# A change to a kernel

A Trainium2 kernel in Tile. Each change is traced through the code before it is run; then its result is given, and at the end why.

## The inputs

From the reference program:

~~~python
D_MODEL = 1024
BATCH = 1
SEQ = 128
DEPTH = 2
DEC_BATCH = 1
DEC_SEQ = 256
PAST_LEN = 128
GRID_W = 64
ROPE_BASE = 10000.0
CONV_W = 512
CONV_K = 31
DIFF_HEADS = 4
DIFF_HD = 64
DIFF_W = DIFF_HEADS * 2 * DIFF_HD
MLA_HEADS = 8
MLA_NOPE = 64
MLA_ROPE = 32
MLA_QK = MLA_NOPE + MLA_ROPE
MLA_V = 64
MLA_Q_RANK = 384
MLA_KV_RANK = 256
MLA_W = MLA_HEADS * MLA_V
N_BRANCH = 3
D_FF = 4 * D_MODEL
IN_COLS = 2 * CONV_W + 3 * DIFF_W + MLA_Q_RANK + MLA_KV_RANK + MLA_ROPE + N_BRANCH * D_MODEL
Q_BLOCK = 128
EPS = 1e-6
kernel_name = 'hybrid_diffusion_conformer_diffattn_mla_step'
_first_inputs = setup_inputs
_narrow_inputs = setup_inputs
~~~

The reference program's inputs, by name, type and shape:

~~~text
x_prompt: float32 [1, 128, 1024]
x_sample: float32 [1, 256, 1024]
cache_diff_k: float32 [1, 2, 128, 4, 128]
cache_diff_v: float32 [1, 2, 128, 4, 128]
cache_mla_ckv: float32 [1, 2, 128, 256]
cache_mla_kpe: float32 [1, 2, 128, 32]
c: float32 [1, 1024]
c_ctx: float32 [1024]
mod_w: float32 [2, 1024, 6144]
mod_b: float32 [2, 6144]
norm1_g: float32 [2, 1024]
w_in: float32 [2, 1024, 6304]
conv_dw: float32 [2, 31, 512]
conv_b: float32 [2, 512]
conv_norm_g: float32 [2, 512]
w_conv_out: float32 [2, 512, 1024]
diff_q_norm: float32 [2, 64]
diff_k_norm: float32 [2, 64]
diff_lambda: float32 [2, 4, 64]
diff_subln: float32 [2, 128]
w_diff_out: float32 [2, 512, 1024]
mla_q_a_norm: float32 [2, 384]
mla_kv_a_norm: float32 [2, 256]
w_uq: float32 [2, 384, 768]
w_ukv: float32 [2, 256, 1024]
mla_q_norm: float32 [2, 96]
mla_k_norm: float32 [2, 96]
w_mla_out: float32 [2, 512, 1024]
w_out: float32 [2, 1024, 1024]
norm2_g: float32 [2, 1024]
w_up: float32 [2, 1024, 4096]
w_down: float32 [2, 4096, 1024]
~~~

## The kernel

This version passes the check below. Parts that the changes do not touch are left out, as marked.

~~~python
import math
from contextlib import ExitStack
import numpy as np
import concourse.bacc as bacc
import concourse.bass as bass
import concourse.tile as tile
from concourse import mybir
from concourse.bass_utils import run_bass_kernel_spmd
from concourse.masks import make_identity
F32 = mybir.dt.float32
F32R = mybir.dt.float32r
I32 = mybir.dt.int32
BF16 = mybir.dt.bfloat16
AF = mybir.ActivationFunctionType
ALU = mybir.AluOpType
AX = mybir.AxisListType
PSUM = bass.MemoryType.PSUM
P = 128
D = 1024
KD = 8
L = 2
NP = 128
NS = 256
T = NP + NS
NT = 3
NK = 512
CB = 4
CK = 31
PAD = 15
UW = PAD + NP + PAD + NS + PAD
ZW = UW - 2 * PAD
ZSEG = ((0, 0, NP), (NP + PAD, NP, NS))
ZTOK = (0, NP + PAD, 2 * NP + PAD)
DH = 4
MH = 8
FB = 32
EPS = 1e-6
GRID_W = 64
SEGS = ((0, NP, 0), (NP, T, 1))
PV = {}
# ... lines 41 to 45 left out
PVW = _o
ROW = {}
# ... lines 48 to 51 left out
ROWW = _o
RT = {"dc": (0, 64), "dsn": (64, 128), "mc": (128, 160), "msn": (160, 192)}
RTW = 192
AB = 3
MODS = ((0, 1, 8, 8), (2, 2, 1, 4), (3, 1, 8, 8))
def weight_pieces():
    out = []
    def add(key, name, l, nkb, cols, per):
        for i, k0 in enumerate(range(0, nkb, per)):
            out.append(((l, *key, i), name, l, range(k0, min(k0 + per, nkb)), cols))
    def r(a, n):
        return list(range(a, a + n))
    def mod(l, s):
        for p in range(MODS[s][3]):
            a = MODS[s][0] * D + MODS[s][1] * p * P
            add(("mod", s, p), "mod_w", l, KD, r(a, P) + r(a + MODS[s][2] * P, P), 4)
    mod(0, 0)
    for l in range(L):
        for i in range(1 if l == 0 else AB):
# ... lines 71 to 88 left out
        if l == 0:
            mod(0, 2)
            mod(0, 1)
        for i in range(4):
            add(("g", 0, i), "w_in", l, KD, r(3232 + 256 * i, 256), 4)
# ... lines 94 to 96 left out
        for f in range(2):
            for i in range(8):
                add(("up", f, i), "w_up", l, KD, r(2048 * f + 256 * i, 256), 4)
            for i in range(4):
                for j, k0 in enumerate(range(16 * f, 16 * f + 16, 4)):
                    out.append(((l, "dn", f, i, j), "w_down", l, range(k0, k0 + 4), r(256 * i, 256)))
    return out
PIECES = weight_pieces()
WOFF = {}
_o = 0
for _k, _n, _l, _kb, _c in PIECES:
    WOFF[_k] = (_o, len(_kb), len(_c))
    _o += P * len(_kb) * len(_c)
WLEN = _o
PIECE = 1024
W = {"rm": 9, "rx": 8.5, "c0": 3.5, "c1": 2, "qh": 2, "mh": 5.5, "qT": 12.5, "kT": 20, "s0": 3.5, "s": 4.5, "t": 3, "od": 9, "mq": 7.5, "mk": 11.5, "ms": 7.5, "mt": 0.5, "ma": 2, "bc": 11}
ENGINES = {mybir.EngineType.PE, mybir.EngineType.Activation, mybir.EngineType.DVE}
SLOT = {"ot": 848, "z": 400, "tmp": 400, "tmpA": 400, "x": 512}
AHEAD = 400
SLOTS = {"h": 16, "z": 5, "ot": 1, "o": 12, "cq": 10, "G": 15, "tmp": 4, "tmpA": 3, "e": 3, "eT": 2, "x": 16}
PBANKS = {"mm": 3, "sc": 2, "tw": 1, "ta": 1, "av": 1}
TE = T + 2
class Body:
    def __init__(self, ctx, tc, t):
        self.tc, self.nc, self.t = tc, tc.nc, t
        self.V, self.A, self.E = self.nc.vector, self.nc.scalar, self.nc.tensor
        self.ctx = ctx
        self.n = 0
        self.todo, self.flags = [], set()
        self.cp = ctx.enter_context(tc.tile_pool(name="cp", bufs=1))
        self.wp = ctx.enter_context(tc.tile_pool(name="wp", bufs=1))
        self.hp = ctx.enter_context(tc.tile_pool(name="hp", bufs=1))
        self.dp = ctx.enter_context(tc.tile_pool(name="dp", bufs=1, space=bass.MemoryType.DRAM))
        self.ps = ctx.enter_context(tc.tile_pool(name="ps", bufs=1, space=PSUM))
    def nm(self, s):
        self.n += 1
        return f"{s}_{self.n}"
    def tl(self, pool, shape, tag, bufs=1, dt=F32):
        return pool.tile(shape, dt, tag=tag, name=self.nm(tag), bufs=bufs)
    def slot(self, tag, w=T, dt=F32):
        t = (self.xp if tag == "x" else self.hp).tile([P, SLOT.get(tag, T)], dt, tag=tag, name=self.nm(tag), bufs=SLOTS[tag])
        return t[:, :w]
    def psum(self, tag):
        return self.ps.tile([P, 512], F32, tag=tag, name=self.nm(tag),
                            bufs=PBANKS[tag])
    def raw(self, key, pool=None):
        off, nk, nc_ = WOFF[key]
        w = self.tl(pool or self.wp, [P, PIECE], "wr", 8 if pool else 4)
        with self.tc.high_priority(AHEAD):
            self.nc.sync.dma_start(
                out=w[:, : nk * nc_],
                in_=self.t["wts"][off : off + P * nk * nc_].rearrange("(p n) -> p n", p=P),
            )
        return w, nk, nc_
    def piece(self, key):
        return self.split(self.raw(key))
    def split(self, raw):
        w, nk, nc_ = raw
        n = nk * nc_
        hi = self.tl(self.wp, [P, PIECE], "wh", 4, F32R)
        lo = self.tl(self.wp, [P, PIECE], "wl", 3, F32R)
        with self.tc.high_priority(AHEAD):
            self.A.copy(hi[:, :n], w[:, :n])
            self.V.tensor_tensor(lo[:, :n], w[:, :n], hi[:, :n].bitcast(F32), ALU.subtract)
        return (hi[:, :n].rearrange("p (k c) -> p k c", k=nk),
                lo[:, :n].rearrange("p (k c) -> p k c", k=nk))
    def passes(self, ps, ah, al, bh, bl, start, stop):
        self.E.matmul(ps, ah, bh, start=start, stop=False)
        self.E.matmul(ps, ah, bl, start=False, stop=False)
        self.E.matmul(ps, al, bh, start=False, stop=stop)
    def fm(self, pss, keys, act, n=T, first=True, last=True):
        k0, nk = 0, len(act)
        for key in keys:
            hi, lo = self.piece(key)
            kn = hi.shape[1]
            for j, k in ((j, k) for j in range(len(pss)) for k in range(kn)):
                c = slice(j * P, j * P + P)
                ah, al = act[k0 + k]
                self.passes(pss[j][:, :n], hi[:, k, c], lo[:, k, c], ah, al, first and k0 + k == 0, last and k0 + k == nk - 1)
                yield 1
            k0 += kn
    def fm2(self, pss, keys, act, n=T):
        m = len(keys[0])
        per = len(act) // m
        for i in range(m):
            for ps, key in zip(pss, keys):
                yield from self.fm(ps, [key[i]], act[per * i : per * i + per], n, first=i == 0, last=i == m - 1)
    def tm(self, pss, n, keys, acts):
        k0, nk = 0, len(acts[0])
        for key in keys:
            hi, lo = self.piece(key)
            kn = hi.shape[1]
            for ps, act in zip(pss, acts):
                for k in range(kn):
                    ah, al = act[k0 + k]
                    self.passes(ps[:, :n], ah, al, hi[:, k, :], lo[:, k, :], k0 + k == 0, k0 + k == nk - 1)
                    yield n / T
            k0 += kn
    def after(self, n, f):
        self.todo.append([n, f])
    def tick(self, w):
        for e in self.todo:
            e[0] -= w
        while self.todo and self.todo[0][0] <= 0:
            self.todo.pop(0)[1]()
    def weave(self, main, *sides):
        st = [[g, 0, None] for g in sides]
        def step(e):
            if e[2] and e[2] not in self.flags:
                return False
            d = next(e[0], StopIteration)
            if d is StopIteration:
                st.remove(e)
            else:
                e[2] = d if isinstance(d, str) else None
                e[1] = 0 if e[2] else e[1] + d
            return True
        for w in main:
            if isinstance(w, str):
                while w not in self.flags:
                    assert any([step(e) for e in list(st)]), (w, [e[2] for e in st])
                continue
            self.tick(w)
            for e in list(st):
# ... lines 221 to 228 left out
    def finish(g):
        try:
            while True:
                next(g)
        except StopIteration as e:
            return e.value
    @staticmethod
    def tok(act, tt):
        s = slice(tt * P, tt * P + P)
        return [(h[:, s], l[:, s]) for h, l in act]
    def rsqrt(self, v, n):
        V = self.V
# ... lines 241 to 244 left out
        V.tensor_scalar(h, v.bitcast(I32), 1, None, op0=ALU.logical_shift_right)
# ... lines 246 to 255 left out
    def rstd_bc(self, acc, toks, ahead=0):
        V = self.V
        st = self.psum("tw")
        for i, o in enumerate(toks):
            self.E.matmul(st[:, i : i + 1], acc[:, o : o + P], self.ones[:, :1], start=True, stop=True)
        v = self.tl(self.hp, [P, 4], "nwv", 2)
        dg = self.slot("tmp")
        with self.tc.high_priority(ahead):
            V.tensor_scalar(v[:, :NT], st[:, :NT], EPS, None, op0=ALU.add)
            y = self.rsqrt(v[:, :NT], NT)
            for i in range(NT):
                self.link = V.tensor_scalar(dg[:, i * P : (i + 1) * P], self.ident, y[:, i : i + 1], None,
                                            op0=ALU.mult)
        yield W["bc"]
        bc = self.psum("tw")
        self.E.matmul(bc[:, :T], self.ones, dg, start=True, stop=True)
        yield 1
        return bc
    def square_acc(self, acc, src, scale, first, w=T, tag="tmp"):
        if first:
            self.A.activation(acc[:, :w], src, AF.Square, scale=scale)
        else:
            s = self.slot(tag, ZW)
            self.A.activation(s[:, :w], src, AF.Square, scale=scale)
            self.V.tensor_tensor(acc[:, :w], acc[:, :w], s[:, :w], ALU.add)
    def hl(self, tag="h", w=T):
        return self.slot(tag, w, F32R), self.slot(tag, w, F32R)
    @staticmethod
    def mod_cols(s, p):
        a, d = MODS[s][0] * KD + MODS[s][1] * p, MODS[s][2]
        return slice(a, a + d + 1, d)
    def mod_unit(self, l, s, p, pool=None):
        V, E = self.V, self.E
        ps = self.psum("mm" if pool is None or p % 2 else "av")
        for h in range(2):
            w, _, n = self.raw((l, "mod", s, p, h), pool)
            for j in range(4):
                E.matmul(ps[32 * j : 32 * j + 32, :256], self.cond[:, 4 * h + j, :], w[:, j * 256 : j * 256 + 256],
                         start=h == 0, stop=h == 1, tile_position=(0, 32 * j))
        m = self.tl(pool, [P, 256], "m", 5) if pool else self.slot("tmpA", 256)
        self.A.copy(m, ps[:, :256])
        def rest():
            pt = self.psum("tw")
            for i in range(2):
                E.transpose(pt[:, i * P : i * P + P], m[:, i * P : i * P + P], self.ident)
            t = self.tl(self.cp, [P, 2, 2], "modt", 2)
            V.tensor_reduce(t, pt[:, : 2 * P].rearrange("p (i j c) -> p i c j", i=2, j=4)[:, :, 0:2, :], AX.X, ALU.add)
            b = self.mod_cols(s, p)
            o = PV["modb"][0]
            V.tensor_tensor(self.modT[l][:, b, :], t, self.pv[l][:, o + b.start : o + b.stop : b.step]
                            .unsqueeze(2).to_broadcast([P, 2, 2]), ALU.add)
        if pool:
            return rest
        self.after(4, rest)
    def mod_block(self, l, b):
        V = self.V
        w = self.tl(self.xp, [P, D], "wm", 2)
        with self.tc.high_priority(AHEAD):
            self.nc.sync.dma_start(out=w, in_=self.t["modwT"][l, b * P : b * P + P, :])
        for c in range(2):
            j = self.slot("ot", 512).bitcast(BF16)
            V.scalar_tensor_tensor(j, w, 0.5, self.srow[:, c, :], ALU.mult, ALU.mult,
                                   accum_out=self.modT[l][:, b, c : c + 1])
        V.tensor_scalar(self.modT[l][:, b, :], self.modT[l][:, b, :],
                        self.pv[l][:, PV["modb"][0] + b : PV["modb"][0] + b + 1], None, op0=ALU.add)
    def scale_vec(self, l, blk, gname):
        a = self.tl(self.cp, [P, KD, 2], "scv", 2)
        g = self.pv[l][:, PV[gname][0] : PV[gname][1]]
        self.V.scalar_tensor_tensor(a, self.modT[l][:, blk : blk + KD, :], 1.0,
                                    g.unsqueeze(2).to_broadcast([P, KD, 2]), ALU.add, ALU.mult)
        return a
    def norm_consts(self, l, gname, sh, sc):
        self.na = self.scale_vec(l, sc, gname)
        self.nb = self.modT[l][:, sh : sh + KD, :]
    def ahead(self, b):
        V, A = self.V, self.A
        t = self.slot("tmp", TE)
        for s, e, c in SEGS:
            V.tensor_scalar(t[:, s:e], self.x[b][:, s:e], self.na[:, b, c : c + 1], None, op0=ALU.mult)
        V.tensor_copy(t[:, T:TE], self.nb[:, b, :])
        hi, lo = self.hl("x", TE)
        A.copy(hi, t)
        V.tensor_tensor(lo, t, hi.bitcast(F32), ALU.subtract)
        return hi, lo
    def norm_block(self, b, bc):
        g = self.norm_steps(b, bc)
        next(g)
        return next(g)
    def norm_steps(self, b, bc):
        hi, lo = self.hl()
        t = self.slot("tmpA")
        for s, e, c in SEGS:
            self.V.scalar_tensor_tensor(t[:, s:e], self.x[b][:, s:e], self.na[:, b, c : c + 1],
                                        bc[:, s:e], ALU.mult, ALU.mult)
            self.A.activation(hi[:, s:e], t[:, s:e], AF.Identity, bias=self.nb[:, b, c : c + 1], scale=1.0)
        yield
        for s, e, c in SEGS:
            self.V.scalar_tensor_tensor(lo[:, s:e], t[:, s:e], self.nb[:, b, c : c + 1], hi[:, s:e].bitcast(F32),
                                        ALU.add, ALU.subtract)
        yield hi, lo
    def rstd_sb(self, r, n):
        self.flags.discard("rstd")
        yield n
        bc = yield from self.rstd_bc(self.acc, (0, P, 2 * P), AHEAD)
        with self.tc.high_priority(AHEAD):
            self.A.copy(r, bc[:, :T])
        self.flags.add("rstd")
    def g_tile(self):
        return self.slot("G")
    def residual(self, l, ps, b, gate, ahead, sq):
        x = self.x[b]
        for s, e, c in SEGS:
            self.V.scalar_tensor_tensor(x[:, s:e], ps[:, s:e], self.modT[l][:, gate + b, c : c + 1],
                                        x[:, s:e], ALU.mult, ALU.add)
        if ahead:
            self.ah.append(self.ahead(b))
        if sq:
            if b == 0:
                self.acc = self.slot("z", ZW)
            self.square_acc(self.acc, x, 1.0 / 32.0, b == 0)
    def setup(self):
        nc, t, V = self.nc, self.t, self.V
        sp = ExitStack()
        self.sp = sp.enter_context(self.tc.tile_pool(name="sp", bufs=1))
        self.sp_close = sp.close
        craw = self.tl(self.cp, [P, KD, 2], "craw")
        self.cond = self.tl(self.cp, [P, KD, 32], "cond")
        th = self.tl(self.cp, [P, KD, 2], "cth")
        with self.tc.high_priority(1 << 16):
            nc.scalar.dma_start(out=craw, in_=t["cond"])
            V.memset(self.cond, 0.0)
            self.A.activation(th, craw, AF.Tanh, scale=0.5)
            V.tensor_scalar(th, th, 0.5, 0.5, op0=ALU.mult, op1=ALU.add)
            V.tensor_tensor(self.cond[:, :, 0:2], th, craw, ALU.mult)
        self.pv, self.modT = [], []
        for l in range(L):
            pv = self.tl(self.cp, [P, PVW], f"pv{l}")
            if l == 0:
                nc.gpsimd.dma_start(out=pv, in_=t["pv"][l])
            self.pv.append(pv)
            self.modT.append(self.tl(self.cp, [P, 48, 2], f"modT{l}"))
        self.x = [self.slot("G") for _ in range(KD)]
        self.xd = self.dp.tile([P, KD, T], F32, name="xd")
        self.ident = self.tl(self.cp, [P, P], "ident")
        make_identity(nc, self.ident)
# ... lines 401 to 405 left out
    def cond_rows(self):
        self.srow = self.tl(self.xp, [P, 2, D], "srow")
        self.nc.gpsimd.dma_start(out=self.srow, in_=self.t["condrow"].partition_broadcast(P))
        for c in range(2):
            for i in range(0, D, 256):
                th = self.slot("tmp", 256)
                v = self.srow[:, c, i : i + 256]
                self.A.activation(th, v, AF.Tanh, scale=0.5)
                self.V.scalar_tensor_tensor(v, th, 1.0, v, ALU.add, ALU.mult)
    def load_row(self, l, queue):
        self.rowt = self.tl(self.cp, [P, ROWW], "row")
        queue.dma_start(out=self.rowt, in_=self.t["row"][l].partition_broadcast(P))
    def consts(self):
        q = self.nc.sync
        q.dma_start(out=self.rt, in_=self.t["rope"])
        self.load_row(0, q)
        q.dma_start(out=self.pv[1], in_=self.t["pv"][1])
    def layer_consts(self, l):
        V, nc = self.V, self.nc
        row = self.rowt
        def r(n):
            return row[:, ROW[n][0] : ROW[n][1]]
# ... lines 428 to 452 left out
        self.neglam = self.tl(self.cp, [P, 1], "neglam")
        V.tensor_tensor(self.neglam, s[:, 1:2], s[:, 0:1], ALU.subtract)
        V.tensor_scalar(self.neglam, self.neglam, -li, None, op0=ALU.add)
        self.sub = self.tl(self.cp, [P, 1], "sub")
# ... lines 457 to 464 left out
    def rope(self, x, tab, n, w):
        V = self.V
        cg, sg = tab
        q = w // 4
        def half(a, k):
            return a.rearrange("p n (a h j) -> p n a h j", a=2, h=2)[:, :, :, k, :]
        for i in range(2):
            tm = self.slot("tmp", n * w).rearrange("p (n w) -> p n w", n=n)
            for h in range(2):
                V.tensor_tensor(half(tm, h), half(x[:, i], 1 - h),
# ... lines 475 to 477 left out
            V.tensor_tensor(x[:, i], x[:, i], tm, ALU.add)
    def sumsq(self, dst, src, scale, n, d, tag="tmp"):
        s = self.slot(tag, ZW)[:, : n * d].rearrange("p (n d) -> p n d", d=d)
        self.A.activation(s, src, AF.Square, scale=scale)
        self.V.tensor_reduce(dst, s, AX.X, ALU.add)
    def qkv(self, l, h, c):
        V, A, t = self.V, self.A, self.t
# ... lines 485 to 489 left out
        for i in range(3):
# ... lines 491 to 500 left out
            for tt, ps in enumerate(pss):
                if i == 2:
                    A.copy(v[:, tt, :], ps[:, :256])
                    if e:
                        V.tensor_copy(self.pe[:, tt, :], ps[:, 256:288])
                    continue
                A.copy(xs[:, tt, :], ps[:, :256])
                self.sumsq(ss[:, 4 * tt : 4 * tt + 4], xs[:, tt, :].rearrange("p (n d) -> p n d", d=64), 0.125, 4, 64)
            if i == 2:
                self.nc.scalar.dma_start(out=t["nv"][l][:, cs], in_=v[:, 0, :])
                self.flags.add(f"v{c}")
                continue
            V.tensor_scalar(ss, ss, EPS, None, op0=ALU.add)
            y = self.rsqrt(ss, NT * 4)
# ... lines 515 to 528 left out
    def qkv_T(self, l, c):
        A, E = self.A, self.E
        d = self.d[c]
        for i in range(2):
# ... lines 533 to 540 left out
            for hh in range(2):
# ... lines 542 to 544 left out
                if i == 0:
                    a, b = PV["dq"]
                    A.activation(dst[:, hh, 0:P], pt[:, 0:P], AF.Identity, scale=self.pv[l][:, a:b])
                    A.copy(dst[:, hh, P:T], pt[:, P:T])
                else:
                    A.copy(dst[:, hh, 0:T], pt[:, :T])
                yield W["qh"]
        self.flags.add(f"kT{c}")
    def cproj(self, l, h):
        V, A = self.V, self.A
        self.accq = self.slot("z", ZW)
        self.acck = self.slot("z", ZW)
        self.cq, self.hold = [], []
        for i in range(3):
            pss = [self.psum("mm") for _ in range(2 if i < 2 else 1)]
            yield from self.fm(pss, [(l, "c", i, k) for k in range(len(pss))], h)
            for j, ps in enumerate(pss):
                b = 2 * i + j
                if b < 3:
                    hi = self.slot("cq", T, F32R)
                    lo = self.slot("cq", T, F32R)
                    g = self.pv[l][:, PV["qa"][0] + b : PV["qa"][0] + b + 1]
                    A.activation(hi, ps[:, :T], AF.Identity, scale=g)
                    V.scalar_tensor_tensor(lo, ps[:, :T], g, hi.bitcast(F32), ALU.mult, ALU.subtract)
                    self.cq.append((hi, lo))
                    self.square_acc(self.accq, ps[:, :T], 384 ** -0.5, b == 0)
                else:
                    x = self.slot("z")
                    A.copy(x, ps[:, :T])
                    self.hold.append(x)
                    self.square_acc(self.acck, x, 1.0 / 16.0, b == 3)
        self.flags.add("c")
    def cproj_norms(self, l):
        V, A, E, t = self.V, self.A, self.E, self.t
# ... lines 579 to 581 left out
        for i in range(NT):
            E.matmul(st[:, i : i + 1], self.accq[:, i * P : i * P + P], self.ones[:, :1], start=True, stop=True)
        self.cqe = self.tl(self.ap, [P, NT], "cqe", 1)
        V.tensor_scalar(self.cqe, st[:, :NT], EPS, EPS, op0=ALU.add, op1=ALU.mult)
        self.flags.add("cqe")
        yield W["c1"]
        bc = yield from self.rstd_bc(self.acck, (0, P, 2 * P))
        cc = self.slot("tmp", 256).rearrange("p (b t) -> p b t", b=2)
        self.nc.sync.dma_start(out=cc, in_=t["cckvT"][l])
        ch = self.tl(self.ap, [P, 2, P], "cch", 1, F32R)
        cl = self.tl(self.ap, [P, 2, P], "ccl", 1, F32R)
        A.copy(ch, cc)
        V.tensor_tensor(cl, cc, ch.bitcast(F32), ALU.subtract)
        self.ckc = [(ch[:, b, :], cl[:, b, :]) for b in range(2)]
        self.ckv = []
        for b in range(2):
            x = self.hold[b]
            g = self.pv[l][:, PV["kva"][0] + b : PV["kva"][0] + b + 1]
            V.scalar_tensor_tensor(x, x, g, bc[:, :T], ALU.mult, ALU.mult)
            self.nc.scalar.dma_start(out=t["nckv"][l][:, b, :], in_=x[:, 0:P])
            hi = self.slot("cq", T, F32R)
            lo = self.slot("cq", T, F32R)
            A.copy(hi, x)
            V.tensor_tensor(lo, x, hi.bitcast(F32), ALU.subtract)
            self.ckv.append((hi, lo))
        yield 4
        kss = self.tl(self.ap, [P, 4], "kss", 1)
        pe = self.pe
        self.nc.scalar.dma_start(out=t["npe"][l], in_=pe[:, 0, :])
        sq = self.slot("tmp", P).rearrange("p (t d) -> p t d", t=4)
        V.tensor_tensor(sq, pe, pe, ALU.mult)
        V.tensor_reduce(kss, sq, AX.X, ALU.add)
# ... lines 614 to 622 left out
    def softmax2(self, q, k, tt, k0, n, scale, s1):
        V, A, E = self.V, self.A, self.E
# ... lines 625 to 627 left out
        if n <= 256 and q[0].shape[0] > 64:
            sc = self.psum("sc")
            parts = [sc[:, c * n : c * n + n] for c in range(2)]
            for c in range(2):
                E.matmul(parts[c], q[c][:, qs], k[c][:, ks], start=True, stop=True)
            V.tensor_reduce(nm, sc[:, : 2 * n].rearrange("p (c k) -> p c k", c=2), AX.X, ALU.max, negate=True)
        else:
            parts = []
            for c in range(2):
                sc = self.psum("sc")
                E.matmul(sc[:, :n], q[c][:, qs], k[c][:, ks], start=True, stop=True)
                V.tensor_reduce(nm[:, c : c + 1], sc[:, :n], AX.X, ALU.max, negate=True)
                parts.append(sc[:, :n])
        V.tensor_tensor(nm, nm, scale, ALU.mult)
        es = []
        for c in range(2):
            e = self.slot("e")
            A.activation(e[:, :n], parts[c], AF.Exp, bias=nm[:, c : c + 1], scale=scale[:, c : c + 1],
                         accum_out=s1[:, c : c + 1])
            es.append(e)
        return es
    def weightsT(self, e, n):
        pt = self.psum("ta")
        for j in range(0, n, P):
            self.E.transpose(pt[:, j : j + P], e[:, j : j + P], self.ident)
        eT = self.slot("eT")
        self.A.copy(eT[:, :n], pt[:, :n])
        return eT
    def to_fm(self, o, gain):
        V, A, E = self.V, self.A, self.E
        pt = self.psum("ta")
        for tt in range(NT):
            E.transpose(pt[:, tt * P : tt * P + P], o[:, tt, :], self.ident)
        hi = self.slot("o", T, F32R)
        lo = self.slot("o", T, F32R)
        A.activation(hi, pt[:, :T], AF.Identity, scale=gain)
        V.scalar_tensor_tensor(lo, pt[:, :T], gain, hi.bitcast(F32), ALU.mult, ALU.subtract)
        return hi, lo
    def diff_attention(self, c):
        V, A, E = self.V, self.A, self.E
# ... lines 668 to 689 left out
        for i, (tt, hd) in enumerate(units):
            nxt = scores(*units[i + 1]) if i + 1 < len(units) else None
            yield W["s"]
            k0, n = (0, P) if tt == 0 else (P, T)
# ... lines 694 to 701 left out
            if hd == 0:
                continue
            s1 = st[tt]
            a3 = av[:, :256].rearrange("p (h e) -> p h e", h=2)
            A.copy(o[:, :, tt, :], a3)
            m2 = ms[:, 2 * tt : 2 * tt + 2]
            self.sumsq(m2, o[:, :, tt, :], P ** -0.5, 2, P, "tmpA")
# ... lines 709 to 721 left out
        for k in range(2):
            self.od.append(self.to_fm(o[:, k], self.sub))
            yield 2
        self.flags.add(f"od{c}")
    def mla_q(self, l, g):
        V, A = self.V, self.A
# ... lines 728 to 731 left out
        pss = [self.psum("mm") for _ in range(NT)]
        yield from self.tm(pss, 384, [(l, "uq", g, 0), (l, "uq", g, 1)], [self.tok(self.cq, tt) for tt in range(NT)])
        yield "cqe"
        for tt, ps in enumerate(pss):
            A.copy(xs[:, tt, :], ps[:, :384])
            s4 = ss[:, 4 * tt : 4 * tt + 4]
            self.sumsq(s4, xs[:, tt, :].rearrange("p (n d) -> p n d", d=96), 96 ** -0.5, 4, 96)
# ... lines 739 to 748 left out
    def mla_kv(self, l, g):
        V, A = self.V, self.A
        yield "ckv"
        hi, lo = self.piece((l, "ukv", g, 0))
        vm = self.tl(self.ap, [P, 4, 256], "v", 3)
        ks = []
        for pr in range(2):
# ... lines 756 to 759 left out
            for i in range(2):
                tt = 2 * pr + i
                ps = self.psum("mm")
                act = self.tok(self.ckv, tt) if tt < NT else self.ckc
                for k in range(2):
                    self.passes(ps, *act[k], hi[:, k, :], lo[:, k, :], k == 0, k == 1)
                    yield 1.3
                p4 = ps.rearrange("p (n d) -> p n d", d=128)
                A.copy(kr[:, i, :, 0:64], p4[:, :, 0:64])
                A.copy(vm[:, tt, :].rearrange("p (n d) -> p n d", d=64), p4[:, :, 64:128])
                s4 = ss[:, 4 * i : 4 * i + 4]
                self.sumsq(s4, kr[:, i, :, 0:64], 96 ** -0.5, 4, 64)
# ... lines 772 to 775 left out
            V.tensor_tensor(kr[:, :, :, 64:96], self.kpe[:, 2 * pr : 2 * pr + 2, :].unsqueeze(2).to_broadcast([P, 2, 4, 32]),
                            y.rearrange("p (i n) -> p i n", i=2).unsqueeze(3).to_broadcast([P, 2, 4, 32]), ALU.mult)
            ks.append(kr)
        self.m[g].update(ks=ks, vm=vm)
        self.flags.add(f"mk{g}")
    def mla_T(self, l, g):
        A, E = self.A, self.E
# ... lines 783 to 800 left out
        for pr in range(2):
            kT = self.tl(self.ap, [P, 2, NK], "kT", 3)
            for i in range(2):
# ... lines 804 to 809 left out
                yield W["mh"]
            m["pairs"].append((qs[pr], kT))
        self.flags.add(f"mkT{g}")
    def mla_attention(self, g):
        V, A, E = self.V, self.A, self.E
        yield f"mkT{g}"
        pairs, vm, qsc = (self.m[g][n] for n in ("pairs", "vm", "qsc"))
        for pr, (qT, kT) in enumerate(pairs):
            for tt in range(NT):
# ... lines 819 to 828 left out
                for i in range(2):
                    eT.append(self.weightsT(es[i], n))
                    yield W["mt"] if i == 0 else W["ma"]
                if tt == 0:
# ... lines 833 to 842 left out
            hi, lo = self.slot("o", T, F32R), self.slot("o", T, F32R)
            A.copy(hi, av[:, :T])
            V.tensor_tensor(lo, av[:, :T], hi.bitcast(F32), ALU.subtract)
            self.om.append((hi, lo))
            self.flags.add(f"m{2 * g + pr}")
            yield 0.5
        self.flags.add(f"om{g}")
    def conv_in(self, l, b, act, rstd=None):
        V, A = self.V, self.A
        n = T if rstd is None else TE
        tag = "sc" if rstd is not None and b == 1 else "mm"
        pg, pa = self.psum(tag), self.psum(tag)
        yield from self.fm((pg, pa), [(l, "u", b, 0), (l, "u", b, 1)], act, n)
        if rstd is not None:
            yield "rstd"
        self.conv_gate(b, pg, pa, rstd)
    def conv_gate(self, b, pg, pa, rstd=None):
        V, A = self.V, self.A
        th = self.slot("tmp")
        if rstd is None:
            A.activation(th, pg[:, :T], AF.Tanh, scale=0.5)
        else:
            bias = self.tl(self.cp, [P, 4], "ubias")
            V.tensor_scalar(bias[:, 0:2], pg[:, T:TE], 0.5, None, op0=ALU.mult)
            V.tensor_tensor(th, pg[:, :T], rstd, ALU.mult)
            for s, e, c in SEGS:
                A.activation(th[:, s:e], th[:, s:e], AF.Tanh, scale=0.5, bias=bias[:, c : c + 1])
        if rstd is not None:
            V.tensor_copy(bias[:, 2:4], pa[:, T:TE])
            V.tensor_scalar(th, th, 1.0, None, op0=ALU.add)
            av = self.slot("tmp")
            V.tensor_tensor(av, pa[:, :T], rstd, ALU.mult)
        for (z0, s, n), (_, _, c) in zip(ZSEG, SEGS):
            u = self.u[:, b, PAD + z0 : PAD + z0 + n]
            if rstd is None:
                V.scalar_tensor_tensor(u, th[:, s : s + n], 1.0, pa[:, s : s + n], ALU.add, ALU.mult)
            else:
                V.scalar_tensor_tensor(u, av[:, s : s + n], bias[:, 2 + c : 3 + c], th[:, s : s + n], ALU.add, ALU.mult)
    def conv(self, l):
        z = [self.slot("z", ZW) for _ in range(CB)]
        cb = PV["cb"][0]
        acc = self.slot("z", ZW)
        for b in range(CB):
            self.V.tensor_scalar(z[b], self.u[:, b, 0:ZW], self.dw[:, b * CK : b * CK + 1],
                                 self.pv[l][:, cb + b : cb + b + 1], op0=ALU.mult, op1=ALU.add)
            for k in range(1, CK):
                self.V.scalar_tensor_tensor(z[b], self.u[:, b, k : k + ZW],
                                            self.dw[:, b * CK + k : b * CK + k + 1], z[b], ALU.mult, ALU.add)
            self.square_acc(acc, z[b], 512 ** -0.5, b == 0, ZW, "tmpA")
        self.z, self.zacc = z, acc
    def conv_norm(self):
        V, A = self.V, self.A
        yield "z"
        bc = yield from self.rstd_bc(self.zacc, ZTOK)
        for b in range(CB):
            ch = self.slot("cq", T, F32R)
            cl = self.slot("cq", T, F32R)
            g = self.cgh[:, b : b + 1]
            zr = self.slot("tmp", ZW)
            th = self.slot("tmp", ZW)
            for z0, s, n in ZSEG:
                V.tensor_tensor(zr[:, s : s + n], self.z[b][:, z0 : z0 + n], bc[:, s : s + n], ALU.mult)
            A.activation(th[:, :T], zr[:, :T], AF.Tanh, scale=g)
            V.scalar_tensor_tensor(zr[:, :T], th[:, :T], 1.0, zr[:, :T], ALU.add, ALU.mult)
            A.activation(ch, zr[:, :T], AF.Identity, scale=g)
            V.scalar_tensor_tensor(cl, zr[:, :T], g, ch.bitcast(F32), ALU.mult, ALU.subtract)
            self.oc.append((ch, cl))
            yield 0
        self.flags.add("oc")
    def gate(self, l, br, i, h):
        out = []
        pss = [self.psum("mm") for _ in range(2)]
        yield from self.fm(pss, [(l, "g", br, i, 0), (l, "g", br, i, 1)], h)
        for ps in pss:
            g = self.g_tile()
            self.A.activation(g, ps[:, :T], AF.Tanh, scale=0.5)
            out.append(g)
        return out
    def branch_out(self, l, key, i, o, gate, m):
        V = self.V
        tag = "sc" if key == "oc" else "mm"
        pss = [self.psum(tag) for _ in range(2)]
        yield from self.fm(pss, [(l, key, i, 0)], o)
        for j, ps in enumerate(pss):
            g = gate[j]
            V.scalar_tensor_tensor(g, g, 1.0, ps[:, :T], ALU.add, ALU.mult)
            if m is not None:
                V.tensor_tensor(m[2 * i + j], m[2 * i + j], g, ALU.add)
    def first_norm(self):
        V, m = self.V, self.modT[0]
# ... lines 933 to 935 left out
        def rest(b):
            rests[b]()
            g = PV["n1"][0] + b
            V.tensor_scalar(na[:, b, :], m[:, 8 + b, :], 1.0, self.pv[0][:, g : g + 1], op0=ALU.add, op1=ALU.mult)
        def norm(*bs):
            for b in bs:
                if b >= 0:
                    steps[b] = self.norm_steps(b, r)
                    next(steps[b])
                else:
                    h[~b] = next(steps[~b])
        def split(*ks):
            for k in ks:
                for c in range(2):
                    w[c, k] = self.split(raws[c, k])
        def conv(*ks):
            for k in ks:
                for c in range(2):
                    hi, lo = w[c, k // 4]
                    for j in range(2):
                        cs = slice(j * P, j * P + P)
                        self.passes(pss[c][j][:, :T], hi[:, k % 4, cs], lo[:, k % 4, cs], *h[k], k == 0, k == KD - 1)
        w, raws = {}, {}
        with self.tc.manual_schedule(engines=ENGINES):
# ... lines 960 to 965 left out
            for b in range(KD):
# ... lines 967 to 971 left out
                if b == 0:
                    next(rs)
                rests.append(self.mod_unit(0, 0, b, self.sp))
                if b == 1:
                    bc = self.finish(rs)
                    r = self.slot("G")
                    self.A.copy(r, bc[:, :T])
                if b == 2:
                    pss = [[self.psum(tag) for _ in range(2)] for tag in ("mm", "sc")]
# ... lines 981 to 997 left out
    def mixers(self, l):
# ... lines 999 to 1001 left out
        else:
            r = self.slot("G")
            def first():
                for b in range(AB):
                    yield from self.conv_in(l, b, self.ah, r)
            self.weave(first(), self.rstd_sb(r, W["rx"]))
            self.xs.close()
            h = [self.norm_block(b, r) for b in range(KD)]
        ap = ExitStack()
        self.ap = ap.enter_context(self.tc.tile_pool(name=f"ap{l}", bufs=1))
# ... lines 1012 to 1018 left out
        self.xp = self.xs.enter_context(self.tc.tile_pool(name=f"xp{l}", bufs=1))
# ... lines 1020 to 1022 left out
        for i in range(4):
            gc = yield from self.gate(l, 0, i, h)
            yield from self.branch_out(l, "oc", i, self.oc, gc, m)
            for b in (2 * i, 2 * i + 1):
                hi, lo = self.hl()
                self.A.activation(hi, m[b], AF.Copy, scale=0.5)
                self.V.scalar_tensor_tensor(lo, m[b], 0.5, hi.bitcast(F32), ALU.mult, ALU.subtract)
                out.append((hi, lo))
                x = self.slot("G")
                self.nc.gpsimd.dma_start(out=x, in_=self.t["xT"][:, b, :] if l == 0 else self.xd[:, b, :])
                self.x.append(x)
            if i == 0:
                self.cond_rows()
            for b in early[2 * i : 2 * i + 2]:
                self.mod_block(l, b)
        for i in range(0, 4, 2):
            pss = [[self.psum(tag) for _ in range(2)] for tag in ("mm", "sc")]
            keys = [[(l, "wo", c, k) for k in range(2)] for c in (i, i + 1)]
            if i == 0:
                yield from self.fm2(pss, keys, out)
            for c in range(2):
                if i > 0:
                    yield from self.fm(pss[c], keys[c], out)
                for j, ps in enumerate(pss[c]):
                    self.residual(l, ps, 2 * (i + c) + j, 16, True, True)
    def dense(self, l, h, m):
        units = [(s, p) for s in (2, 1) for p in range(MODS[s][3])] if l == 0 else []
        def unit(n):
            for _ in range(n):
                if units:
                    self.mod_unit(0, *units.pop(0))
                    yield 4
# ... lines 1055 to 1066 left out
        for i in range(4):
            m += yield from self.gate(l, 1, i, h)
            yield from unit(1)
            if l > 0 and i == 0:
                yield from self.mla_kv(l, 0)
            if i == (1 if l == 0 else 2):
                yield from self.mla_q(l, 1)
            if i == (2 if l == 0 else 3):
                yield from self.mla_kv(l, 1)
        yield "od1"
        for i in range(4):
            yield from self.branch_out(l, "od", i, self.od, m[2 * i : 2 * i + 2], None)
            yield from unit(1)
        self.flags.add("od")
        gm = []
        for i in range(4):
            gm += yield from self.gate(l, 2, i, h)
            yield from unit(1)
        yield "om1"
        self.conv(l)
        for i in range(4):
            yield from self.branch_out(l, "om", i, self.om, gm[2 * i : 2 * i + 2], m)
            if i == 0:
                self.flags.add("z")
            yield from unit(1)
        yield from unit(len(units))
        yield "oc"
    def chains(self, l):
        for c in range(2):
            yield from self.qkv_T(l, c)
        yield from self.cproj_norms(l)
        for g in range(2):
            yield from self.mla_T(l, g)
        yield from self.conv_norm()
    def attention(self):
        for c in range(2):
            yield from self.diff_attention(c)
        for g in range(2):
            yield from self.mla_attention(g)
    def mlp(self, l):
        V, A = self.V, self.A
        rstd = self.slot("G")
        side = self.rstd_sb(rstd, W["rm"])
        self.weave(self.mlp_dense(l, rstd), side)
    def mlp_dense(self, l, rstd):
        V, A = self.V, self.A
        act = self.ah
        last = l + 1 == L
        todo = [(l, b) for b in range(40, 48)] if l > 0 else []
        if not last:
            todo += [(l + 1, b) for b in (*range(16), *range(24, 40))]
        def mod():
            if todo:
                with self.tc.issue_after(self.link.ins):
                    self.mod_block(*todo.pop(0))
        for f in range(2):
            fs = []
            for i in range(0, 8, 2):
                pss = [[self.psum(tag) for _ in range(2)] for tag in ("mm", "sc")]
                keys = [[(l, "up", f, c, k) for k in range(2)] for c in (i, i + 1)]
                if f + i == 0:
                    yield from self.fm2(pss, keys, act, TE)
                    yield "rstd"
                for ps2, key in zip(pss, keys):
                    if f + i > 0:
                        yield from self.fm(ps2, key, act, TE)
                    for ps in ps2:
                        r = self.slot("tmp", TE)
                        V.tensor_copy(r[:, T:TE], ps[:, T:TE])
                        V.tensor_tensor(r[:, :T], ps[:, :T], rstd, ALU.mult)
                        for s, e, c in SEGS:
                            A.activation(r[:, s:e], r[:, s:e], AF.Relu, bias=r[:, T + c : T + c + 1])
                        A.activation(r[:, :T], r[:, :T], AF.Square)
                        hi, lo = self.slot("h", T, F32R), self.slot("o" if len(fs) < 12 else "cq", T, F32R)
                        A.copy(hi, r[:, :T])
                        V.tensor_tensor(lo, r[:, :T], hi.bitcast(F32), ALU.subtract)
                        fs.append((hi, lo))
                    mod()
            if f == 1 and not last:
                self.norm_consts(l + 1, "n1", 0, 8)
                self.ah = []
            for i in range(4):
                pp = [self.psum("mm" if i % 2 == 0 else "sc") for _ in range(2)]
                yield from self.fm(pp, [(l, "dn", f, i, j) for j in range(4)], fs)
                for j in range(2):
                    b = 2 * i + j
                    with self.tc.high_priority(2000):
                        self.residual(l, pp[j], b, 40, *[f == 1 and not last] * 2)
                    if f == 1:
                        dst = self.t["yT"] if last else self.xd
                        self.nc.scalar.dma_start(out=dst[:, b, :], in_=self.x[b])
                    mod()
    def run(self):
        self.setup()
        for l in range(L):
            if l > 0:
                self.load_row(l, self.nc.gpsimd)
                self.layer_consts(l)
            self.finish(self.mixers(l))
            self.mlp(l)
        self.xs.close()
def blocks(a, n):
    return np.ascontiguousarray(np.moveaxis(a.reshape(*a.shape[:-1], n, P), -1, 0))
def rope_tables():
    out = np.zeros((P, 2, RTW), np.float32)
    tok = np.arange(NS)
    pos = np.stack([tok // GRID_W, tok % GRID_W], 1).astype(np.float32)
    for w, cn, sn in ((64, "dc", "dsn"), (32, "mc", "msn")):
        half = w // 2
        inv = np.float32(10000.0) ** (-np.arange(0, half, 2, dtype=np.float32) / np.float32(half))
        ang = pos[:, :, None] * inv
        c, s = np.cos(ang), np.sin(ang)
        cc = np.stack([c, c], 2).reshape(NS, w)
        ss = np.stack([-s, s], 2).reshape(NS, w)
        for n, v in ((cn, cc), (sn, ss)):
            out[:, :, RT[n][0] : RT[n][1]] = v.reshape(2, P, w).transpose(1, 0, 2)
    return out
def arrays(i):
    f = {k: np.asarray(v) for k, v in i.items()}
    a = {}
    wts = np.empty(WLEN, np.float32)
    for key, name, l, kb, cols in PIECES:
        off, nk, nc_ = WOFF[key]
        w = f[name][l][kb[0] * P : (kb[-1] + 1) * P, :]
        c = np.asarray(cols)
        cuts = np.split(c, np.where(np.diff(c) != 1)[0] + 1)
        w = np.concatenate([w[:, q[0] : q[-1] + 1] for q in cuts], 1)
        wts[off : off + P * nk * nc_] = w.reshape(nk, P, nc_).transpose(1, 0, 2).reshape(-1)
    a["wts"] = wts
    x = np.concatenate([f["x_prompt"][0], f["x_sample"][0]], 0)
    a["xT"] = np.ascontiguousarray(x.reshape(T, KD, P).transpose(2, 1, 0))
    cond = np.stack([f["c_ctx"], f["c"][0]], 0)
# ... lines 1199 to 1204 left out
        def put(n, v):
            pv[l, : v.shape[0], PV[n][0] : PV[n][1]] = v
# ... lines 1207 to 1229 left out
OUTS = {"yT": (P, KD, T), "nk": (L, P, 512), "nv": (L, P, 512), "nckv": (L, P, 2, P), "npe": (L, P, 32)}
def kernel(**inputs):
    nc = bacc.Bacc("TRN2", target_bir_lowering=False, num_devices=1, dynamic_dma_scratch_size=2048)
    arr = arrays(inputs)
    t = {n: nc.dram_tensor(n, a.shape, mybir.dt.from_np(a.dtype), kind="ExternalInput").ap() for n, a in arr.items()}
    for n, s in OUTS.items():
        t[n] = nc.dram_tensor(n, s, F32, kind="ExternalOutput").ap()
# ... lines 1237 to 1244 left out
~~~

## The check

Each version is built for the chip and then run in the instruction-level simulator with its race detector on. The run must end, and the outputs must be finite and agree with the reference within bounds. A version can fail by a data race, a semaphore race, a deadlock, NaN or inf, wrong values, a read of memory that it has not written, or a refusal by the build. The simulator fills memory that was never written with NaN and refuses most reads of bytes that still belong to an earlier tile. Tile gives a tile its slot at its first write; tiles of one tag take their slots in the order in which the code first writes them, while other ready work may be reordered; a deadlock over slots is found when the kernel is built.

## Change 1, to the kernel above

~~~diff
--- before.py
+++ after.py
@@ -337,12 +337,12 @@
         A.copy(hi, t)
         V.tensor_tensor(lo, t, hi.bitcast(F32), ALU.subtract)
         return hi, lo
-    def norm_block(self, b, bc):
-        g = self.norm_steps(b, bc)
+    def norm_block(self, b, bc, tag="h"):
+        g = self.norm_steps(b, bc, tag)
         next(g)
         return next(g)
-    def norm_steps(self, b, bc):
-        hi, lo = self.hl()
+    def norm_steps(self, b, bc, tag="h"):
+        hi, lo = self.hl(tag)
         t = self.slot("tmpA")
         for s, e, c in SEGS:
             self.V.scalar_tensor_tensor(t[:, s:e], self.x[b][:, s:e], self.na[:, b, c : c + 1],
@@ -1119,28 +1119,43 @@
             if todo:
                 with self.tc.issue_after(self.link.ins):
                     self.mod_block(*todo.pop(0))
+        def square(ps, fs, ahead):
+            if ahead:
+                r = self.slot("tmp", TE)
+                V.tensor_copy(r[:, T:TE], ps[:, T:TE])
+                V.tensor_tensor(r[:, :T], ps[:, :T], rstd, ALU.mult)
+                for s, e, c in SEGS:
+                    A.activation(r[:, s:e], r[:, s:e], AF.Relu, bias=r[:, T + c : T + c + 1])
+            else:
+                r = self.slot("tmp", T)
+                A.activation(r, ps[:, :T], AF.Relu)
+            A.activation(r[:, :T], r[:, :T], AF.Square)
+            hi, lo = self.slot("h", T, F32R), self.slot("o" if len(fs) < 12 else "cq", T, F32R)
+            A.copy(hi, r[:, :T])
+            V.tensor_tensor(lo, r[:, :T], hi.bitcast(F32), ALU.subtract)
+            fs.append((hi, lo))
         for f in range(2):
             fs = []
             for i in range(0, 8, 2):
                 pss = [[self.psum(tag) for _ in range(2)] for tag in ("mm", "sc")]
                 keys = [[(l, "up", f, c, k) for k in range(2)] for c in (i, i + 1)]
                 if f + i == 0:
-                    yield from self.fm2(pss, keys, act, TE)
-                    yield "rstd"
+                    for k in range(2):
+                        for c in range(2):
+                            if (k, c) == (1, 1):
+                                yield "rstd"
+                                h = [self.norm_block(b, rstd, "x") for b in range(4)]
+                            yield from self.fm(pss[c], [keys[c][k]], act[4 * k : 4 * k + 4], TE, first=k == 0, last=k == 1)
+                    for b in range(4):
+                        h.append(self.norm_block(4 + b, rstd, "x"))
+                        square(pss[b // 2][b % 2], fs, True)
+                    act = h
+                    mod()
+                    continue
                 for ps2, key in zip(pss, keys):
-                    if f + i > 0:
-                        yield from self.fm(ps2, key, act, TE)
+                    yield from self.fm(ps2, key, act)
                     for ps in ps2:
-                        r = self.slot("tmp", TE)
-                        V.tensor_copy(r[:, T:TE], ps[:, T:TE])
-                        V.tensor_tensor(r[:, :T], ps[:, :T], rstd, ALU.mult)
-                        for s, e, c in SEGS:
-                            A.activation(r[:, s:e], r[:, s:e], AF.Relu, bias=r[:, T + c : T + c + 1])
-                        A.activation(r[:, :T], r[:, :T], AF.Square)
-                        hi, lo = self.slot("h", T, F32R), self.slot("o" if len(fs) < 12 else "cq", T, F32R)
-                        A.copy(hi, r[:, :T])
-                        V.tensor_tensor(lo, r[:, :T], hi.bitcast(F32), ALU.subtract)
-                        fs.append((hi, lo))
+                        square(ps, fs, False)
                     mod()
             if f == 1 and not last:
                 self.norm_consts(l + 1, "n1", 0, 8)
~~~

### Trace

1. The diff, in order.
 - `norm_block` and `norm_steps` gain `tag`. `self.hl(tag)` can now draw its two F32R tiles from tag "x" (16 slots, pool `xp`) as well as "h".
 - `square` is split out of the loop. It has one path with rstd and bias (`tmp`, TE columns) and one plain Relu path (`tmp`, T columns).
 - The first `up` pair (`f + i == 0`) unrolls `fm2`. It moves `yield "rstd"` before the last quarter, builds eight normalised blocks `h` in "x" slots, squares four banks, sets `act = h`, calls `mod()` once and continues.
 - Every other `up` pair uses `self.fm(ps2, key, act)` with n = T and `square(ps, fs, False)`, with `mod()` after each `ps2`.

2. Accumulation in the unrolled block. The order is (k,c) = (0,0), (0,1), (1,0), (1,1), the same as `fm2`. Each call passes one key and four blocks, so `first and k0 + k == 0` gives start only at k=0, block 0, and `last and k0 + k == nk - 1` gives stop only at k=1, block 3. The four outputs are two "mm" and two "sc" tiles, each `[P, 512]` fp32, a full bank. So no `first_mm` clears another group's bits; the Trainium skill's PSUM page gives the zero region as one bank across the written quadrants. 386 and 384 columns both fit.

3. Are there enough "x" slots? `self.ah` holds 8 × 2 = 16, which is all of them. At (1,1), `norm_block(b, rstd, "x")` for b = 0..3 needs eight. `act[0:4]` was last read by calls (0,0) and (0,1), both emitted earlier, so those eight come free without needing anything later. Blocks 4..7 are emitted after call (1,1), the last reader of `act[4:8]`, and take the other eight. First writes follow hi 0, lo 0, hi 1, and so on, matching the release order block by block. The later `ahead(b)` calls at f = 1 need slots that `h` holds. The last readers of `h` are the f = 1, i = 6 matmuls, and the `dn` products that feed `residual` need all sixteen `fs`, hence those matmuls anyway. No cycle appears.

4. Other tags. `tmpA` has 3 slots of 400 columns and the norms use them one after another. `tmp` is 400 wide against 386. "h", "o" and "cq" receive the same sixteen pairs per f as before. The `x` tile is 512 wide and `hl(tag)` slices 384, the width `fm` reads at n = T. `xp` stays open through `mlp`, since it already held `ah`.

5. Is `rstd` ready, and could a stale flag let main through? `rstd_sb` discards "rstd" on its first step and adds it after `A.copy(r, bc[:, :T])`. Main yields 2 × 4 = 8 per call, so 24 numbers pass before the string. The side asks for 9 + 11 + 1 = 21. The inner weave lines are partly left out, but the string branch steps the side until the flag is present. `rstd` is therefore written in code before the norms read it.

6. Values. `norm_steps` yields x·na·rstd + nb as hi plus lo, so W·h needs neither rstd nor bias, and the plain Relu is right. `self.na` and `self.nb` are those that `ahead` used for this same `ah`; the next `norm_consts` comes only at f = 1. `self.x[b]` is changed by `residual` in the f = 0 `dn` loop, after the norms. ACT reads PSUM legally and writes SBUF.

7. The `mod()` count. The removed loop had `mod()` at the level of `for ps2, key`, so twice per i. Before the change, each f had 4 × 2 = 8 `up` calls and 4 × 2 = 8 `dn` calls, 32 over both f. The list for l = 0 is `todo += [(l + 1, b) for b in (*range(16), *range(24, 40))]`, 16 + 16 = 32 entries. Supply and demand were exactly equal.

8. After the change: f = 0, i = 0 gives 1 call, then `continue`. f = 0, i = 2, 4, 6 give 6, and `dn` gives 8, so 15. f = 1 gives 8 + 8 = 16. The total is 31. `todo.pop(0)` takes from the front, so trip 1 pops (1,0), trip 16 pops (1,15), trip 17 pops (1,24), trip 31 pops (1,38). Entry (1,39) is left when the generator ends, and no line after the loops drains `todo`.

9. Does something else write `modT[1][:, 39, :]`? `mod_block` is the column writer for layer 1. The units in `dense` are `if l == 0`, and the `mod_unit` in `first_norm` is layer 0. In `mixers`, `early[2 * i : 2 * i + 2]` for four i reaches at most eight blocks; the list is left out. Layer 1 needs 48 blocks: 32 from `todo` in layer 0, 8 from `range(40, 48)` in its own mlp, and 16..23 remaining, exactly eight. `early` has no room for 39 without dropping a block that the passing version needs. In `setup`, `modT{l}` is allocated without a printed memset (some lines of `setup` are left out).

10. Who reads block 39? Blocks 24..39 are the section-2 pairs in `MODS` (`(3, 1, 8, 8)`: p with p + 8), i.e. shift 24..31 and scale 32..39 of the second norm. `scale_vec` reads `self.modT[l][:, blk : blk + KD, :]` with KD = 8. The call for layer 1's second norm lies in a left-out part of `mixers`, but `MODS` and the analogous `norm_consts(l + 1, "n1", 0, 8)` point to blk = 32, covering column 39. Those two floats per partition were never written. The tile sits in `cp`, and its tag `modT1` has no earlier owner, so the bytes hold the simulator's NaN fill. The `scalar_tensor_tensor` in `scale_vec` reads them, and from there `na[:, 7, :]`, `ahead(7)` and every `up` product of layer 1 would be NaN.

11. Layer 1's own list has 8 entries against 31 calls, so it drains. `issue_after(self.link.ins)` still finds `link`, set by `rstd_bc` before the first `mod()`. Nothing further appears there.

12. Weighing. Slots, PSUM groups, flags and arithmetic of the rearrangement hold. One lost `mod()` leaves layer 1's modulation block 39 unwritten on every schedule. The first symptom should be the read of that never-written column in layer 1's second norm; NaN in the outputs is its consequence and the nearest alternative label. The forecast is failure by an unwritten read.

Verdict before the run: it reads memory that it has not written, or goes out of bounds (chance of passing: 4 in 100).

### Result

The version read memory that it had not written, or went out of bounds.

~~~text
RuntimeError: Attempt to read data for sbuf tensor modT1_7_84 (id: 12) accessed memory that's partially uninitialized
~~~

## Trying a fix

Steps 7, 8 and 10 found this fault: `modT1_7_84` is layer 1's `modT`, whose block 39 never leaves `todo` after 31 `mod()` calls for 32 entries. The repair must restore the second call in the `f + i == 0` branch, where it was lost, keeping the original spacing elsewhere.

~~~diff
--- before.py
+++ after.py
@@ -1152,4 +1152,5 @@
                     act = h
                     mod()
+                    mod()
                     continue
                 for ps2, key in zip(pss, keys):
~~~

Layer 0 again makes 16 `mod()` calls per f, 32 in all, so (1, 39) is written before layer 1 reads it. The extra call only takes the next "wm" and "ot" slots in turn, after the norms and squares are emitted, so no slot cycle appears. The remaining risk is a race or value error later in layer 1 that the early stop hid; steps 2 to 6 make that unlikely. Chance of passing: 90 in 100.

The patched version passed the check.

The passing run confirms that restoring the second `mod()` call ends the unwritten read and that no second fault was hidden behind it in the simulator; the patched version was not run on a chip. The patch cures the fault, because block 39 is really computed, and it gives up nothing of the change. The two calls now stand together after the squares, where the kernel before the change had one after each `ps2`.

## Why change 1 failed

The rule that decides the case comes from the code: each call of `mod()` serves at most one entry of `todo`, and nothing drains the list after the loops. Before the change the call stood inside `for ps2, key in zip(pss, keys):`, in the first `up` trip too, so in layer 0 calls and entries matched exactly, with none to spare.

Refusing unwritten bytes is the checker's rule. A chip would be harmed too (not run): layer 1 would use whatever bytes lay there as its modulation for block 39.

The trace in hindsight. The forecast was right. Steps 7 and 8 decided it, and both hold.

Steps 9 and 10 rested on left-out lines: the contents of `early` and the second norm's `norm_consts` call. The message settles that some of `modT1` was read unwritten, and that this was met before any NaN in an output; it does not name the instruction that read it. The patched version passes with the rest of the change as it was, so the doubts about slots, PSUM groups, the flag and the plain Relu path are settled for the simulator.

To carry over. When a loop's first trip is unrolled into its own branch with `continue`, count how often each side call of the removed body still runs, and compare the total with the length of the work list it pops, above all when nothing drains the list at the end.
